# A change to a kernel

A Trainium2 kernel in Tile. Each change is traced through the code before it is run; then its result is given, and at the end why.

## The inputs

From the reference program:

~~~python
D_MODEL = 1024
BATCH = 1
SEQ = 512
DEPTH = 2
GRID_W = 64
CTX_LEN = 256
D_CONV = 512
CONV_K = 31
D_SSD = 512
SSD_HEADDIM = 64
SSD_HEADS = D_SSD // SSD_HEADDIM
SSD_GROUPS = 2
SSD_STATE = 128
SSD_CONV_K = 5
SSD_CHUNK = 128
D_BC = SSD_GROUPS * SSD_STATE
D_XBC = D_SSD + 2 * D_BC
D_MIX = D_CONV + D_SSD
D_IN = 2 * D_CONV + D_SSD + D_XBC + 2 * SSD_HEADS
MOE_GROUPS = 4
MOE_PER_GROUP = 4
N_EXPERTS = MOE_GROUPS * MOE_PER_GROUP
MOE_TOPK = 2
EXPERT_FF = 256
RMS_EPS = 1e-6
LN_EPS = 1e-5
kernel_name = "hymba_conformer_ssd_hmoe_prefix_dit"
_drawn_inputs = setup_inputs
def setup_inputs(seed: int = 0) -> dict:
    key = jax.random.key(seed)
    ks = iter(jax.random.split(key, 40))
    f32 = jnp.float32
    def nrm(shape, scale):
        return scale * jax.random.normal(next(ks), shape, f32)
    def gain(shape):
        return 1.0 + nrm(shape, 0.02)
    dt0 = jnp.exp(jax.random.uniform(next(ks), (DEPTH, 2, SSD_HEADS), f32,
                                     math.log(1e-3), math.log(1e-1)))
    return {
        "x": nrm((BATCH, SEQ, D_MODEL), 1.0),
        "c": nrm((BATCH, D_MODEL), 1.0),
        "ctx": nrm((BATCH, CTX_LEN, D_MODEL), 1.0),
        "c_ctx": nrm((D_MODEL,), 1.0),
        "w_ada": nrm((DEPTH, D_MODEL, 6 * D_MODEL), 0.5 * D_MODEL ** -0.5),
        "b_ada": nrm((DEPTH, 6 * D_MODEL), 0.02),
        "g_mix": gain((DEPTH, D_MODEL)),
        "g_ffn": gain((DEPTH, D_MODEL)),
        "w_in": nrm((DEPTH, D_MODEL, D_IN), D_MODEL ** -0.5),
        "conv_w": nrm((DEPTH, CONV_K, D_CONV), CONV_K ** -0.5),
        "conv_b": nrm((DEPTH, D_CONV), 0.02),
        "conv_ln_g": gain((DEPTH, D_CONV)),
        "conv_ln_b": nrm((DEPTH, D_CONV), 0.02),
        "ssd_conv_w": nrm((DEPTH, SSD_CONV_K, D_XBC), SSD_CONV_K ** -0.5),
        "ssd_conv_b": nrm((DEPTH, D_XBC), 0.02),
        "dt_bias": dt0 + jnp.log(-jnp.expm1(-dt0)),
        "a_log": jnp.log(jax.random.uniform(next(ks), (DEPTH, 2, SSD_HEADS), f32, 1.0, 16.0)),
        "d_skip": gain((DEPTH, SSD_HEADS)),
        "ssd_norm_g": gain((DEPTH, D_SSD)),
        "w_out": nrm((DEPTH, D_MIX, D_MODEL), D_MIX ** -0.5),
        "w_router_group": nrm((DEPTH, D_MODEL, MOE_GROUPS), D_MODEL ** -0.5),
        "b_router_group": nrm((DEPTH, MOE_GROUPS), 0.01),
        "w_router_expert": nrm((DEPTH, D_MODEL, N_EXPERTS), D_MODEL ** -0.5),
        "b_router_expert": nrm((DEPTH, N_EXPERTS), 0.01),
        "w_gate": nrm((DEPTH, N_EXPERTS, D_MODEL, EXPERT_FF), D_MODEL ** -0.5),
        "w_up": nrm((DEPTH, N_EXPERTS, D_MODEL, EXPERT_FF), D_MODEL ** -0.5),
        "w_down": nrm((DEPTH, N_EXPERTS, EXPERT_FF, D_MODEL), EXPERT_FF ** -0.5),
        "g_final": gain((D_MODEL,)),
    }
def setup_inputs(seed=0):
    import zlib
    import numpy as np
    out = dict(_drawn_inputs(seed))
    spreads = {}
    factors = {'ctx': 3.786,
     'c_ctx': 3.158,
     'g_mix': 3.989,
     'g_ffn': 3.431,
     'conv_b': 4.487,
     'conv_ln_g': 7.657,
     'conv_ln_b': 6.524,
     'ssd_conv_b': 4.738,
     'd_skip': 64.0,
     'ssd_norm_g': 6.37,
     'b_router_group': 8.0,
     'b_router_expert': 8.0,
     'g_final': 9.855}
    for name, (base, spread) in spreads.items():
        noise = np.random.default_rng([zlib.crc32(name.encode()), seed]).standard_normal(out[name].shape)
        drawn = base * np.exp(spread * noise) if base else spread * noise
        out[name] = jnp.asarray(drawn.astype(out[name].dtype))
    for name, factor in factors.items():
        out[name] = (out[name] * factor).astype(out[name].dtype)
    return out
~~~

## The kernel

This version passes the check below. Parts that the changes do not touch are left out, as marked.

~~~python
from contextlib import ExitStack
import concourse.bass as bass
import concourse.tile as tile
from concourse import mybir
from concourse.bass import ds
from concourse._compat import with_exitstack
F32 = mybir.dt.float32
F32R = mybir.dt.float32r
BF = mybir.dt.bfloat16
I32 = mybir.dt.int32
AF = mybir.ActivationFunctionType
OP = mybir.AluOpType
AX = mybir.AxisListType
PSUM = bass.MemoryType.PSUM
DRAM = bass.MemoryType.DRAM
P = 128
D = 1024
NL, NX = 512, 256
NT = NL + NX
K8 = 8
NE = 16
NH = 8
RMS_EPS = 1e-6
LN_EPS = 1e-5
EXTRA = (5, 1)
MAXOV = (11, 7)
def bcast(src, offset, ap):
    return bass.AP(tensor=src.tensor, offset=src.offset + offset, ap=ap)
@with_exitstack
def hybrid_kernel(ctx: ExitStack, tc: tile.TileContext, x, c, ctxt, c_ctx, w_ada, b_ada, g_mix, g_ffn,
                  w_in, conv_w, conv_b, conv_ln_g, conv_ln_b, ssd_conv_w, ssd_conv_b, dt_bias, a_log,
                  d_skip, ssd_norm_g, w_out, w_rg, b_rg, w_re, b_re, w_gate, w_up, w_down, g_final,
                  out, dbg=None, stop=None):
    nc = tc.nc
    dbg = dbg or (lambda *a: None)
    V, G, S, T = nc.vector, nc.gpsimd, nc.scalar, nc.tensor
    const = ctx.enter_context(tc.tile_pool(name="const", bufs=1))
    main = ctx.enter_context(tc.tile_pool(name="main", bufs=1))
    sml = ctx.enter_context(tc.tile_pool(name="sml", bufs=2))
    psum = ctx.enter_context(tc.tile_pool(name="psum", bufs=2, space=PSUM))
    dram = ctx.enter_context(tc.tile_pool(name="dram", bufs=1, space=DRAM))
    def mm_tile():
        return psum.tile([P, 1024], F32, name="mm")
    def tp_tile():
        return psum.tile([P, 512], F32, name="tp")
    def sm_tile():
        return psum.tile([P, 512], F32, name="sm")
    def load_x():
        t = main.tile([P, 6, D], F32, name="bigA")
        nc.sync.dma_start(out=t[:, 0:4, :], in_=x[0].rearrange("(c p) d -> p c d", p=P))
        nc.sync.dma_start(out=t[:, 4:6, :], in_=ctxt[0].rearrange("(c p) d -> p c d", p=P))
        return t
    start_stack = ExitStack()
    startp = start_stack.enter_context(tc.tile_pool(name="startp", bufs=1))
    crow = startp.tile([16, P], F32, name="crow")
    nc.sync.dma_start(out=crow[0:8, :], in_=c[0].rearrange("(k p) -> k p", p=P))
    nc.sync.dma_start(out=crow[8:16, :], in_=c_ctx.rearrange("(k p) -> k p", p=P))
    X = load_x()
    prow = startp.tile([120, P], F32, name="prow")
    for off, n, src in ((0, 8, conv_b), (8, 8, conv_ln_g), (16, 8, conv_ln_b), (24, 16, ssd_conv_b)):
        G.dma_start(out=prow[off:off + n, :], in_=src.rearrange("l (k p) -> (l k) p", p=P))
    G.dma_start(out=prow[40:120, :], in_=ssd_conv_w.rearrange("l t (k p) -> (l t k) p", p=P))
    cwrow = startp.tile([124, 2, P], F32, name="cwrow")
    G.dma_start(out=cwrow, in_=conv_w.rearrange("l t (k p) -> (t k) l p", p=P))
    dtb = const.tile([P, 2, 16], F32, name="dtb")
    G.dma_start(out=dtb.rearrange("p l e -> p (l e)"), in_=bcast(dt_bias, 0, [[0, P], [1, 32]]))
    alog = const.tile([P, 2, 16], F32, name="alog")
    G.dma_start(out=alog.rearrange("p l e -> p (l e)"), in_=bcast(a_log, 0, [[0, P], [1, 32]]))
    dsk = const.tile([P, 2, 8], F32, name="dsk")
    G.dma_start(out=dsk.rearrange("p l e -> p (l e)"), in_=bcast(d_skip, 0, [[0, P], [1, 16]]))
    rb = const.tile([P, 2, 20], F32, name="rb")
    G.dma_start(out=rb[:, :, 0:4], in_=bcast(b_rg, 0, [[0, P], [4, 2], [1, 4]]))
    G.dma_start(out=rb[:, :, 4:20], in_=bcast(b_re, 0, [[0, P], [16, 2], [1, 16]]))
    wr = const.tile([P, 2, K8, 32], F32, name="wr")
    V.memset(wr, 0.0)
    G.dma_start(out=wr[:, :, :, 0:4].rearrange("p l k e -> p (l k) e"),
                in_=w_rg.rearrange("l (k p) e -> p (l k) e", p=P))
    G.dma_start(out=wr[:, :, :, 4:20].rearrange("p l k e -> p (l k) e"),
                in_=w_re.rearrange("l (k p) e -> p (l k) e", p=P))
    ones = const.tile([P, P], F32, name="ones")
    V.memset(ones, 1.0)
    inv512 = const.tile([P, P], F32, name="inv512")
    V.memset(inv512, 1.0 / 512.0)
    def tri(name, pat, cm, op, dt=F32):
        t = const.tile([P, P], dt, name=name)
        G.affine_select(out=t, in_=ones, pattern=[[pat, P]], compare_op=op, fill=0.0, base=0,
                        channel_multiplier=cm)
        return t
    ident = tri("ident", 1, -1, OP.is_equal)
    LE = tri("LE", 1, -1, OP.is_ge)
    GE = tri("GE", -1, 1, OP.is_ge)
    GT = tri("GT", -1, 1, OP.is_gt)
    LT = tri("LT", 1, -1, OP.is_gt)
    LTb = const.tile([P, P], BF, name="LTb")
    V.tensor_copy(LTb, LT)
    onesb = const.tile([P, P], BF, name="onesb")
    V.memset(onesb, 1.0)
    sel8 = const.tile([P, 4, 2], F32, name="sel8")
    G.affine_select(out=sel8, in_=ones[:, 0:8].rearrange("p (j s) -> p j s", s=2),
                    pattern=[[-32, 4], [-1, 2]], compare_op=OP.is_equal, fill=0.0, base=0,
                    channel_multiplier=1)
    selsum = const.tile([P, 20], F32, name="selsum")
    tmp4 = startp.tile([P, 4, 20], F32, name="tmp4")
    G.affine_select(out=tmp4, in_=ones[:, 0:80].rearrange("p (j s) -> p j s", s=20),
                    pattern=[[-32, 4], [-1, 20]], compare_op=OP.is_equal, fill=0.0, base=0,
                    channel_multiplier=1)
    V.tensor_reduce(selsum, tmp4.rearrange("p j s -> p s j"), axis=AX.X, op=OP.add)
    iota128 = const.tile([P, P], F32, name="iota128")
    G.iota(iota128, pattern=[[1, P]], base=0, channel_multiplier=0, allow_small_or_imprecise_dtypes=True)
    tokid = const.tile([P, 6], F32, name="tokid")
    G.iota(tokid, pattern=[[P, 6]], base=0, channel_multiplier=1, allow_small_or_imprecise_dtypes=True)
    base16 = const.tile([P, 16], F32, name="base16")
    G.iota(base16, pattern=[[P, 16]], base=0, channel_multiplier=0, allow_small_or_imprecise_dtypes=True)
    zrow = const.tile([P, 8], F32, name="zrow")
    V.memset(zrow, 0.0)
    mhalf = const.tile([P, 8], F32, name="mhalf")
    V.memset(mhalf, -0.5)
    def columns(rows, n, name, pool=const):
        ps = sm_tile()
        T.transpose(ps[:, :n], rows, ident[:n, :n])
        t = pool.tile([P, n], F32, name=name)
        V.tensor_copy(t, ps[:, :n])
        return t
# ... lines 124 to 126 left out
    csil = startp.tile([P, 16], F32, name="csil")
    S.activation(csil, ccol, AF.Silu)
    cstat = const.tile([P, K8, 16, 2], F32, name="cstat")
    V.tensor_copy(cstat, csil.rearrange("p (s k) -> p k s", s=2)[:, :, None, :].to_broadcast([P, K8, 16, 2]))
    start_stack.close()
    adad = {}
    adaT = {}
    def ada_steps(l, t):
        bt = main.tile([P, 512], F32, name="ad", bufs=3)
        nc.sync.dma_start(out=bt, in_=bcast(b_ada, l * 6144 + t * 2048, [[512, 4], [0, 32], [1, 512]]))
        gm = None
        if t != 1:
            gm = main.tile([P, 512], F32, name="ad", bufs=3)
            lo = 64 if t == 0 else 0
            V.memset(gm[64 - lo:128 - lo, :], 1.0)
            src = g_mix if t == 0 else g_ffn
            nc.sync.dma_start(out=gm[lo:lo + 64, :], in_=bcast(src, l * D, [[512, 2], [0, 32], [1, 512]]))
            V.tensor_scalar(bt[lo:lo + 64, :], bt[lo:lo + 64, :], 1.0, None, op0=OP.add)
        ps = sm_tile()
        for k in range(K8):
            w = main.tile([P, 2048], F32, name="wraw", bufs=3)
            nc.sync.dma_start(out=w, in_=w_ada[l, k * P:(k + 1) * P, t * 2048:(t + 1) * 2048])
            for j in range(4):
                T.matmul(ps[32 * j:32 * j + 32, :], cstat[:, k].rearrange("p r s -> p (r s)"),
                         w[:, j * 512:(j + 1) * 512], start=(k == 0), stop=(k == K8 - 1))
            if k < K8 - 1:
                yield
        sb = bt
        V.tensor_add(sb, ps, bt)
        if gm is not None:
            V.tensor_mul(sb, sb, gm)
        if t == 0:
            ps = sm_tile()
            for cc in range(4):
                T.matmul(ps[:, cc * 8:cc * 8 + 8], sb[:, cc * P:(cc + 1) * P],
                         sel8.rearrange("p j s -> p (j s)"), start=True, stop=True)
            at = const.tile([P, 4, 4, 2], F32, name=f"adaT{l}")
            V.tensor_copy(at.rearrange("p c j s -> p (c j s)"), ps[:, 0:32])
            adaT[l] = at
        else:
            ad = dram.tile([P, 512], F32, name=f"ada{l}{t}")
            nc.scalar.dma_start(out=ad, in_=sb)
            adad[l, t] = ad
        yield
    queue = []
    def ada_fill(n):
        while n and queue:
            if next(queue[0], "end") == "end":
                queue.pop(0)
            else:
                n -= 1
    def shift1(l, k, s):
        return adaT[l][:, k % 4, k // 4, s:s + 1]
    def gain1(l, k, s):
        return adaT[l][:, k % 4, 2 + k // 4, s:s + 1]
    def row_bcast(l, t, jj, s):
        r = main.tile([P, 2, 512], F32, name="t4", bufs=8)
        ad = adad[l, t]
        nc.sync.dma_start(out=r, in_=bcast(ad, (64 * jj + s) * 512, [[0, P], [32 * 512, 2], [1, 512]]))
        return r.rearrange("p h f -> p (h f)")
    def rstd_of(ss, n, width, eps):
        ms = sml.tile([P, 8], F32, name="ms")
        V.tensor_scalar(ms[:, :n], ss[:, :n], 1.0 / width, eps, op0=OP.mult, op1=OP.add)
        r = sml.tile([P, 8], F32, name="rstd")
        G.tensor_tensor(r[:, :n], ms[:, :n], mhalf[:, :n], op=OP.pow)
        return r
    streams = ((0, 4, 0, NL, 0), (4, 6, NL, NT, 1))
    def sumsq(src, ss, i):
        junk = main.tile([P, D], F32, name="t4", bufs=8)
        S.activation(junk, src, AF.Square, accum_out=ss[:, i:i + 1])
    def quarters():
        return [main.tile([P, 4, NT], F32R, name="Hq", bufs=4) for _ in range(4)]
    def modulate(src, n, hi, lo, scale, bias, mode):
        t = main.tile([P, 512], F32, name="t4", bufs=8)
        if mode == 0:
            V.tensor_scalar(t[:, :n], src, scale, bias, op0=OP.mult, op1=OP.add)
        else:
            S.activation(t[:, :n], src, AF.Identity, scale=scale, bias=bias)
        S.copy(hi, t[:, :n])
        (G if mode == 2 else V).tensor_sub(lo, t[:, :n], hi)
    def norm_in(l, X):
        ss = sml.tile([P, 8], F32, name="ss")
        for c0, c1, t0, t1, s in streams:
            for i in range(c0, c1):
                sumsq(X[:, i, :], ss, i)
            r = rstd_of(ss[:, c0:c1], c1 - c0, D, RMS_EPS)
            for i in range(c0, c1):
                V.tensor_scalar(X[:, i, :], X[:, i, :], r[:, i - c0:i - c0 + 1], None, op0=OP.mult)
        raw = None
        if l == 0:
            st = ExitStack()
            raw = st.enter_context(tc.tile_pool(name="rawp", bufs=1)).tile([P, K8, NT], F32, name="raw")
            for c0, c1, t0, t1, s in streams:
                for k in range(K8):
                    ps = tp_tile()
                    for i in range(c0, c1):
                        T.transpose(ps[:, (i - c0) * P:(i - c0 + 1) * P], X[:, i, k * P:(k + 1) * P], ident)
                    (S.copy if k % 2 else V.tensor_copy)(raw[:, k, t0:t1], ps[:, :t1 - t0])
            for _ in ada_steps(0, 0):
                pass
        q = quarters()
        hh, hl = q[0:2], q[2:4]
        for c0, c1, t0, t1, s in streams if l else ((0, 0, 0, NT, 0),):
            for k in range(K8):
                for d0, d1, s in ((t0, t1, s),) if l else ((0, NL, 0), (NL, NT, 1)):
                    n = d1 - d0
                    if raw is None:
                        src = tp_tile()[:, :n]
                        for i in range(c0, c1):
                            T.transpose(src[:, (i - c0) * P:(i - c0 + 1) * P], X[:, i, k * P:(k + 1) * P], ident)
                        mode = k % 2
                    else:
                        src = raw[:, k, d0:d1]
                        mode = 2 if s else 0
                    modulate(src, n, hh[k // 4][:, k % 4, d0:d1], hl[k // 4][:, k % 4, d0:d1],
                             gain1(l, k, s), shift1(l, k, s), mode)
        if raw is not None:
            st.close()
        return (lambda k, a, b: hh[k // 4][:, k % 4, a:b]), (lambda k, a, b: hl[k // 4][:, k % 4, a:b])
    def load_w(src, c0, n, extra=None):
        kper = 8 if n == P else 4
        w = n + (0 if extra is None else 16)
        ts = []
        for k0 in range(0, K8, kper):
            t = main.tile([P, kper, w], F32, name="wp", bufs=2)
            r = src[k0 * P:(k0 + kper) * P]
            nc.sync.dma_start(out=t[:, :, :n], in_=r[:, c0:c0 + n].rearrange("(k p) n -> p k n", p=P))
            if extra is not None:
                nc.sync.dma_start(out=t[:, :, n:w],
                                  in_=r[:, extra:extra + 16].rearrange("(k p) n -> p k n", p=P))
            ts.append(t)
        return ts
    def split_w(raw, eng):
        parts = []
        kper = K8 // len(raw)
        for t in raw:
            hi = main.tile([P, kper, t.shape[2]], F32R, name="t4", bufs=8)
            lo = main.tile([P, kper, t.shape[2]], F32R, name="t4", bufs=8)
            S.copy(hi, t)
            eng.tensor_sub(lo, t, hi)
            parts.append((hi, lo))
        return [(lambda k, a, b, q=q: parts[k // kper][q][:, k % kper, a:b]) for q in range(2)]
    def mm3(dst, k, lh, ll, rh, rl):
        T.matmul(dst, lh, rh, start=(k == 0), stop=False)
        T.matmul(dst, lh, rl, start=False, stop=False)
        T.matmul(dst, ll, rh, start=False, stop=(k == K8 - 1))
    for l in range(2):
        last = l == 1
        hh, hl = norm_in(l, X)
        if l == 0:
            queue.extend(ada_steps(*lt) for lt in ((0, 1), (0, 2), (1, 0), (1, 1), (1, 2)))
        if stop == "norm":
            return
        mix_stack = ExitStack()
        mixp = mix_stack.enter_context(tc.tile_pool(name=f"mix{l}", bufs=1))
        xz = main.tile([P, 2, 6, 512], F32, name="bigA")
        xs, zs = xz[:, 0], xz[:, 1]
        BT = mixp.tile([P, 2, NT], F32, name="BT")
        CT = mixp.tile([P, 2, NT], F32, name="CT")
        vt = [mixp.tile([P, NT], F32, name=f"v{i}") for i in range(4)]
        def proj_T(wh, wl, full):
            ps = mm_tile()
            for k in range(K8):
                for t0, t1 in ((0, NL), (NL, NT))[:2 if full else 1]:
                    mm3(ps[:, t0:t1], k, wh(k, 0, P), wl(k, 0, P),
                        hh(k, t0, t1), hl(k, t0, t1))
            return ps
        ng = NL if last else NT
        wi = w_in[l]
        for i in range(4):
            wh, wl = split_w(load_w(wi, 512 + P * i, P), G)
            ps = proj_T(wh, wl, not last)
            S.activation(vt[i][:, :ng], ps[:, :ng], AF.Sigmoid)
            ada_fill(1)
            wh, wl = split_w(load_w(wi, P * i, P), G)
            ps = proj_T(wh, wl, not last)
            V.tensor_mul(vt[i][:, :ng], ps[:, :ng], vt[i][:, :ng])
            ada_fill(2)
        dtr = mixp.tile([P, 2, 6, 8], F32, name="dtr")
        for half in range(2):
            n = 272 if half == 0 else 256
            wh, wl = split_w(load_w(wi, 1024 + 256 * half, 256, extra=2560 if half == 0 else None), G)
            for i in range(6):
                if last and i >= 4 and half == 1:
                    continue
                only_dt = last and i >= 4
                a = 256 if only_dt else 0
                ps = tp_tile()
                for k in range(K8):
                    mm3(ps[:, a:n], k, hh(k, i * P, (i + 1) * P), hl(k, i * P, (i + 1) * P),
                        wh(k, a, n), wl(k, a, n))
                if not only_dt:
                    S.activation(zs[:, i, half * 256:half * 256 + 256], ps[:, 0:256], AF.Silu)
                if half == 0:
                    V.tensor_add(dtr[:, :, i, :], ps[:, 256:272].rearrange("p (d h) -> p d h", d=2),
                                 dtb[:, l].rearrange("p (d h) -> p d h", d=2))
            ada_fill(3)
        nch = 6
        dts = mixp.tile([P, 2, 6, 8], F32, name="dts")
        dA = mixp.tile([P, 2, 6, 8], F32, name="dA")
        f96 = lambda t: t.rearrange("p d c h -> p (d c h)")
        u = sml.tile([P, 96], F32, name="sp_u")
        den = sml.tile([P, 96], F32, name="sp_d")
        V.tensor_scalar(den, f96(dtr), -1.0, None, op0=OP.mult)
        V.tensor_tensor(den, den, f96(dtr), op=OP.min)
        S.activation(u, den, AF.Exp)
        V.tensor_scalar(den, u, 2.0, None, op0=OP.add)
        V.reciprocal(den, den)
        V.tensor_mul(u, u, den)
        s2 = sml.tile([P, 96], F32, name="sp_s")
        V.tensor_mul(s2, u, u)
        hn = sml.tile([P, 96], F32, name="sp_h")
        V.tensor_scalar(hn, s2, 2.0 / 17.0, 2.0 / 15.0, op0=OP.mult, op1=OP.add)
        for d in (13, 11, 9, 7, 5, 3, 1):
            V.tensor_mul(hn, hn, s2)
            V.tensor_scalar(hn, hn, 2.0 / d, None, op0=OP.add)
        V.tensor_mul(hn, hn, u)
        V.scalar_tensor_tensor(f96(dts), f96(dtr), 0.0, hn, op0=OP.max, op1=OP.add)
        av = sml.tile([P, 16], F32, name="av")
        S.activation(av, alog[:, l], AF.Exp)
        V.tensor_scalar(av, av, -1.0, None, op0=OP.mult)
        V.tensor_mul(dA, dts, av.rearrange("p (d h) -> p d h", d=2)[:, :, None, :].to_broadcast([P, 2, 6, 8]))
        ps = sm_tile()
        dAf, dAb = dA[:, 0].rearrange("p c h -> p (c h)"), dA[:, 1].rearrange("p c h -> p (c h)")
        for a, b, m, r in ((0, 48, LE, dAf), (48, 96, GE, dAb), (96, 144, GT, dAf), (144, 192, LT, dAb),
                           (192, 288, ones, f96(dA))):
            T.matmul(ps[:, a:b], m, r, start=True, stop=True)
        ex = mixp.tile([P, 3, 2, 6, 8], F32, name="ex")
        S.activation(ex.rearrange("p q d c h -> p (q d c h)"), ps[:, :288], AF.Exp)
        V.tensor_mul(ex[:, 1], ex[:, 1], dts)
        def t2_tile():
            return mixp.tile([P, 512], F32, name="t2", bufs=5)
        def hbc(t, d, c, n):
            return t[:, d, c, :, None].to_broadcast([P, NH, n])
        def hview(t):
            return t.rearrange("p (h q) -> p h q", h=NH)
        for ct in range(8):
            wh, wl = split_w(load_w(wi, 1536 + P * ct, P), G)
            full = not (last and ct >= 6)
            ps = proj_T(wh, wl, full)
            xpt = main.tile([P, 776], F32, name="t4", bufs=8)
            for a, b in ((0, 2), (514, 518), (774, 776)):
                G.memset(xpt[:, a:b], 0.0)
            S.copy(xpt[:, 2:514], ps[:, 0:512])
            n = 512
            if full:
                S.copy(xpt[:, 518:774], ps[:, 512:768])
                n = 772
            xa = main.tile([P, 772], F32, name="t4", bufs=8)
            for tap in range(5):
                col = pcol[:, 40 + (l * 5 + tap) * 8 + ct:41 + (l * 5 + tap) * 8 + ct]
                if tap == 0:
                    V.tensor_scalar(xa[:, :n], xpt[:, 0:n], col, None, op0=OP.mult)
                else:
                    V.scalar_tensor_tensor(xa[:, :n], xpt[:, tap:tap + n], col, xa[:, :n],
                                           op0=OP.mult, op1=OP.add)
            bcol = pcol[:, 24 + l * 8 + ct:25 + l * 8 + ct]
            segs = ((0, 512, 0), (512, 768, 516))[:2 if full else 1]
            for t0, t1, a0 in segs:
                if ct < 4:
                    dst = xa[:, a0:a0 + t1 - t0]
                elif ct < 6:
                    dst = BT[:, ct - 4, t0:t1]
                else:
                    dst = CT[:, ct - 6, t0:t1]
                S.activation(dst, xa[:, a0:a0 + t1 - t0], AF.Silu, bias=bcol)
                if ct < 4:
                    pt = tp_tile()
                    nch = (t1 - t0) // P
                    for q in range(nch):
# ... lines 397 to 401 left out
        def tapc(k, ct):
            return cwcol[l][:, k * 4 + ct:k * 4 + ct + 1]
        acc = mixp.tile([P, 4, NT], F32, name="acc")
        def conv_lat(ct, eng):
            src, dst = vt[ct], acc[:, ct]
            eng.tensor_scalar(dst[:, :NL], src[:, :NL], tapc(15, ct), None, op0=OP.mult)
            s3 = src[:, :NL].rearrange("p (r w) -> p r w", w=64)
            d3 = dst[:, :NL].rearrange("p (r w) -> p r w", w=64)
            for k in range(31):
# ... lines 411 to 416 left out
                else:
# ... lines 418 to 420 left out
                    da, sa = dst[:, b0 * 64:b1 * 64], src[:, (b0 + o) * 64:(b1 + o) * 64]
                eng.scalar_tensor_tensor(da, sa, tapc(k, ct), da, op0=OP.mult, op1=OP.add)
        def conv_ctx(ct, eng):
            src, dst = vt[ct], acc[:, ct]
            eng.tensor_scalar(dst[:, NL:NT], src[:, NL:NT], tapc(15, ct), None, op0=OP.mult)
            for k in range(31):
                o = k - 15
                if o == 0:
                    continue
                a0, a1 = NL + max(0, -o), NT - max(0, o)
                eng.scalar_tensor_tensor(dst[:, a0:a1], src[:, a0 + o:a1 + o], tapc(k, ct), dst[:, a0:a1],
                                         op0=OP.mult, op1=OP.add)
        for ct in range(4):
            conv_lat(ct, V)
            if not last:
                conv_ctx(ct, V)
        nt_chunks = ng // P
        for ct in range(4):
            V.tensor_scalar(acc[:, ct, :ng], acc[:, ct, :ng], pcol[:, 4 * l + ct:4 * l + ct + 1], None, op0=OP.add)
        sq = mixp.tile([P, NT], F32, name="v0")
# ... lines 441 to 447 left out
        sq2 = [mixp.tile([P, NT], F32, name=f"v{i}") for i in range(4)]
        for ct in range(4):
            S.activation(sq2[ct][:, :ng], acc[:, ct, :ng], AF.Square)
        for ct in (1, 2, 3):
# ... lines 452 to 460 left out
        for ct in range(4):
            S.activation(acc[:, ct, :ng], acc[:, ct, :ng], AF.Silu, scale=pcol[:, 8 + 4 * l + ct:9 + 4 * l + ct],
                         bias=pcol[:, 16 + 4 * l + ct:17 + 4 * l + ct])
        sng = main.tile([P, 512], F32, name="ad", bufs=3)
        nc.sync.dma_start(out=sng, in_=bcast(ssd_norm_g, l * 512, [[0, P], [1, 512]]))
        Sq = [main.tile([P, 3, 2, 512], F32, name="Hq", bufs=4) for _ in range(2)]
        St = {4: Sq[0][:, 0], 5: Sq[0][:, 1], 0: Sq[0][:, 2], 3: Sq[1][:, 0], 2: Sq[1][:, 1], 1: Sq[1][:, 2]}
        v4 = lambda t: t.rearrange("p d (h q) -> p d h q", h=NH)
        both = lambda t, c, n: t[:, :, c, :, None].to_broadcast([P, 2, NH, n])
        for c in (4, 5, 0, 3, 1, 2):
            xw = main.tile([P, 2, 512], F32, name="t4", bufs=8)
# ... lines 472 to 494 left out
        def prep(c):
            Vf = main.tile([P, NH, P], F32, name="t4", bufs=8)
            Vb = main.tile([P, NH, P], F32, name="t4", bufs=8)
# ... lines 498 to 506 left out
            E = main.tile([P, NH, P], F32, name="t4", bufs=8)
            S.activation(E.rearrange("p h q -> p (h q)"), ps, AF.Exp)
            Kf = main.tile([P, NH, P], F32, name="t4", bufs=8)
            Kb = main.tile([P, NH, P], F32, name="t4", bufs=8)
# ... lines 511 to 517 left out
        def fin(c, E):
            Y = t2_tile()
# ... lines 520 to 522 left out
            for d in dirs:
                H = St[prev[d][c]][:, d]
                for g in range(2):
                    T.matmul(pf[:, d * 512 + g * 256:d * 512 + (g + 1) * 256], CT[:, g, c * P:(c + 1) * P],
                             H[:, g * 256:(g + 1) * 256], start=True, stop=True)
            for i, d in enumerate(dirs):
                t = t2_tile()
                V.tensor_mul(hview(t), hview(pf[:, d * 512:(d + 1) * 512]), hbc(ex[:, 0], d, c, 64))
# ... lines 531 to 544 left out
            ss = sml.tile([P, 8], F32, name="ss")
# ... lines 546 to 554 left out
        mss = [main.tile([P, 4, NT], F32R, name="Hq", bufs=4) for _ in range(2)]
        order = (1, 2, 0, 3) if last else (4, 5, 1, 2, 0, 3)
        ada_fill(99)
        E = prep(order[0])
        for i, c in enumerate(order):
            En = prep(order[i + 1]) if i + 1 < len(order) else None
            fin(c, E)
            E = En
        mcv = [main.tile([P, 4, NT], F32R, name="Hq", bufs=4) for _ in range(2)]
        for ct in range(4):
            S.copy(mcv[0][:, ct, :ng], acc[:, ct, :ng])
            (V if ct % 2 else G).tensor_sub(mcv[1][:, ct, :ng], acc[:, ct, :ng], mcv[0][:, ct, :ng])
        mh = lambda k, a, b: (mcv, mss)[k // 4][0][:, k % 4, a:b]
        ml = lambda k, a, b: (mcv, mss)[k // 4][1][:, k % 4, a:b]
        mix_stack.close()
        if stop == f"mix{l}":
            return
        moe_stack = ExitStack()
        moep = moe_stack.enter_context(tc.tile_pool(name=f"moe{l}", bufs=1))
        nchk = 4 if last else 6
        ntok = nchk * P
        E_x, M_x = EXTRA[l], MAXOV[l]
        nblk = NE + M_x
        nst = (NE + E_x) * P
        h2d = dram.tile([ntok, D], F32, name=f"h2d{l}")
        ysl = dram.tile([nst + 1, D], F32, name=f"ysl{l}")
        nc.sync.dma_start(out=ysl[nst:nst + 1, :].rearrange("o (p k) -> (o p) k", p=P), in_=zrow)
        X1 = main.tile([P, 6, D], F32, name="bigA")
        if not last:
            nc.sync.dma_start(out=X1[:, 0:4, :], in_=x[0].rearrange("(c p) d -> p c d", p=P))
            nc.sync.dma_start(out=X1[:, 4:6, :], in_=ctxt[0].rearrange("(c p) d -> p c d", p=P))
        else:
            nc.sync.dma_start(out=X1[:, 0:4, :], in_=xsave)
        act_streams = streams[:1 if last else 2]
        rows = [row_bcast(l, 1, 0, st[4]) for st in act_streams]
        for n4 in range(4):
            wh, wl = split_w(load_w(w_out[l], 256 * n4, 256), G)
            cs = slice(256 * n4, 256 * n4 + 256)
            for c0, c1, t0, t1, s in act_streams:
                for i0 in range(c0, c1, 2):
                    ps = sm_tile()
                    for i in range(i0, i0 + 2):
                        d = ps[:, (i - i0) * 256:(i - i0 + 1) * 256]
                        for k in range(K8):
                            mm3(d, k, mh(k, i * P, (i + 1) * P), ml(k, i * P, (i + 1) * P), wh(k, 0, 256), wl(k, 0, 256))
                    t = main.tile([P, 2, 256], F32, name="t4", bufs=8)
                    V.tensor_mul(t, ps.rearrange("p (c f) -> p c f", c=2),
                                 rows[s][:, None, cs].to_broadcast([P, 2, 256]))
                    V.tensor_add(X1[:, i0:i0 + 2, cs], X1[:, i0:i0 + 2, cs], t)
        dbg(f"x1_{l}", X1[:, :ng // P], F32)
        if stop == f"wout{l}":
            return
        h2q = [main.tile([P, 4, NT], F32, name="Hq", bufs=4) for _ in range(2)]
        for c0, c1, t0, t1, s in act_streams:
            gr = row_bcast(l, 2, 0, s)
            sr = row_bcast(l, 1, 1, s)
            for i in range(c0, c1):
                ss = sml.tile([P, 8], F32, name="ss")
                sumsq(X1[:, i, :], ss, 0)
                r = rstd_of(ss, 1, D, RMS_EPS)
                h2 = main.tile([P, D], F32, name="t4", bufs=8)
                V.scalar_tensor_tensor(h2, X1[:, i, :], r[:, 0:1], gr, op0=OP.mult, op1=OP.mult)
                V.tensor_add(h2, h2, sr)
                nc.scalar.dma_start(out=h2d[i * P:(i + 1) * P, :], in_=h2)
                for h in range(2):
                    pt = tp_tile()
                    for k in range(4):
                        T.transpose(pt[:, k * P:(k + 1) * P], h2[:, (4 * h + k) * P:(4 * h + k + 1) * P], ident)
                    S.copy(h2q[h][:, :, i * P:(i + 1) * P], pt.rearrange("p (k t) -> p k t", k=4))
        pl = mm_tile()
        for kk in range(2):
            for t0, t1 in ((0, NL), (NL, NT))[:1 if last else 2]:
                for j in range(4):
                    T.matmul(pl[32 * j:32 * j + 32, t0:t1], wr[:, l, kk * 4 + j, :], h2q[kk][:, j, t0:t1],
                             start=(kk == 0), stop=(kk == 1))
        lp = main.tile([P, NT], F32, name="t4", bufs=8)
        V.tensor_copy(lp[:, :ntok], pl[:, :ntok])
        pg = sm_tile()
        for i in range(nchk):
            T.matmul(pg[:, i * 20:(i + 1) * 20], lp[:, i * P:(i + 1) * P], selsum, start=True, stop=True)
        def rt(name, *shape, dt=F32):
            return moep.tile([P, *shape], dt, name=name)
        C = nchk
        lg = rt("lg", C, 20)
        V.tensor_add(lg, pg[:, :C * 20].rearrange("p (c e) -> p c e", c=C), rb[:, l, None, :].to_broadcast([P, C, 20]))
        L4, L16 = lg[:, :, 0:4], lg[:, :, 4:20]
        def bc4(t, n=4):
            return t[:, :, None].to_broadcast([P, C, n])
        def first_onehot(vals, mx, name):
            eq = rt(name + "e", C, 4)
            V.tensor_tensor(eq, vals, bc4(mx), op=OP.is_equal)
            for j in range(1, 4):
                V.tensor_max(eq[:, :, j], eq[:, :, j], eq[:, :, j - 1])
            oh = rt(name, C, 4)
            V.tensor_copy(oh[:, :, 0], eq[:, :, 0])
            V.tensor_sub(oh[:, :, 1:4], eq[:, :, 1:4], eq[:, :, 0:3])
            return oh
# ... lines 652 to 683 left out
        OH = rt("OH", 2, C, 16)
        for q, o in enumerate((oh1, oh2)):
            V.tensor_mul(OH[:, q].rearrange("p c (g e) -> p c g e", g=4), ohg[:, :, :, None].to_broadcast([P, C, 4, 4]),
                         o[:, :, None, :].to_broadcast([P, C, 4, 4]))
# ... lines 688 to 698 left out
        R = rt("R", C, 16)
# ... lines 700 to 715 left out
        SL = rt("SL", C, 16)
# ... lines 717 to 720 left out
        slot = rt("slot", 2, C)
        V.tensor_reduce(slot, OH, axis=AX.X, op=OP.add)
# ... lines 723 to 725 left out
        V.tensor_scalar(slotc, slot, float(nst), None, op0=OP.min)
# ... lines 727 to 732 left out
        RK = [main.tile([P, C, P], F32, name="t4", bufs=8) for q in range(2)]
# ... lines 734 to 736 left out
        BO = rt("BO", 2 * C, nblk, 2)
# ... lines 738 to 753 left out
        eb = moep.tile([1, M_x + 1], F32, name="eb")
        ebc = moep.tile([1, M_x, 16], F32, name="ebc")
# ... lines 756 to 760 left out
        ebi = moep.tile([1, M_x + 1], I32, name="ebi")
        V.tensor_copy(ebi, eb)
        idxd = dram.tile([M_x, P], I32, name=f"idxd{l}")
        cwd = dram.tile([M_x, P], F32, name=f"cwd{l}")
        ebd = dram.tile([M_x, 1], I32, name=f"ebd{l}")
# ... lines 766 to 777 left out
        def load_expert(e, kind):
            if kind == 0:
                ts = [moep.tile([P, 6144], F32, name="we", bufs=1)]
            elif kind == 1:
                ts = [main.tile([P, 3072], F32, name="Hq", bufs=4) for _ in range(2)]
            else:
                ts = [main.tile([P, 2048], F32, name="wraw", bufs=3) for _ in range(3)]
            srcs = [w[l][e] if isinstance(e, int) else w[l][ds(e, 1)].rearrange("a r f -> (a r) f")
                    for w in (w_gate, w_up, w_down)]
            srcs = [sr.rearrange("(p k) f -> p k f", p=P) for sr in srcs]
            W = []
            for j, (sr, nk) in enumerate(zip(srcs, (8, 8, 2))):
                f = 2048 // nk
                parts = []
                if kind == 1:
                    h = nk // 2
                    for q in range(2):
                        v = ts[q][:, j * 1024:(j + 1) * 1024].rearrange("p (k f) -> p k f", k=h)
                        nc.sync.dma_start(out=v, in_=sr[:, q * h:(q + 1) * h, :])
                        parts += [v[:, k, :] for k in range(h)]
                else:
                    t = ts[0][:, j * 2048:(j + 1) * 2048] if kind == 0 else ts[j]
                    v = t.rearrange("p (k f) -> p k f", k=nk)
                    nc.sync.dma_start(out=v, in_=sr)
                    parts = [v[:, k, :] for k in range(nk)]
                W.append(parts)
            return W
        def gather(icol):
            xg = main.tile([P, D], F32, name="t4", bufs=8)
            G.indirect_dma_start(out=xg, out_offset=None, in_=h2d,
                                 in_offset=bass.IndirectOffsetOnAxis(ap=icol, axis=0))
            return xg
        def turn(xg):
            xT = main.tile([P, K8, P], F32, name="t4", bufs=8)
            xg3 = xg.rearrange("t (p k) -> t k p", k=K8)
            for h in range(2):
                pt = tp_tile()
                for k in range(4):
                    T.transpose(pt[:, k * P:(k + 1) * P], xg3[:, 4 * h + k, :], ident)
                (S.copy if h else V.tensor_copy)(xT[:, 4 * h:4 * h + 4, :], pt.rearrange("p (k t) -> p k t", k=4))
            return xT
        def up(w, xT, wcol):
            ph = sm_tile()
            for q in range(2):
                for k in range(K8):
                    T.matmul(ph[:, q * 256:(q + 1) * 256], xT[:, k, :], w[q][k], start=(k == 0), stop=(k == K8 - 1))
            hid = main.tile([P, 512], F32, name="ad", bufs=3)
            S.activation(hid[:, 0:256], ph[:, 0:256], AF.Silu)
            V.scalar_tensor_tensor(hid[:, 0:256], hid[:, 0:256], wcol, ph[:, 256:512], op0=OP.mult, op1=OP.mult)
            return hid
        def turn_hid(hid):
            pt = sm_tile()
            h3 = hid[:, 0:256].rearrange("t (p k) -> t k p", k=2)
            for k in range(2):
                T.transpose(pt[:, k * P:(k + 1) * P], h3[:, k, :], ident)
            V.tensor_copy(hid[:, 256:512], pt[:, 0:256])
            return hid[:, 256:512].rearrange("p (k t) -> p k t", k=2)
        def down(w, hT, dst):
            py = mm_tile()
            for h in range(2):
                for k in range(2):
                    T.matmul(py[:, h * 512:(h + 1) * 512], hT[:, k, :], w[2][k][:, h * 512:(h + 1) * 512],
                             start=(k == 0), stop=(k == 1))
            y = main.tile([P, D], F32, name="t4", bufs=8)
            V.tensor_copy(y[:, 0:512], py[:, 0:512])
            S.copy(y[:, 512:1024], py[:, 512:1024])
            if dst is not None:
                nc.scalar.dma_start(out=dst, in_=y)
            return y
        nb = NE + E_x
        ws, hids = {}, {}
        def fetch(b):
            if b < NE:
                e = b
            else:
                e = nc.sync.value_load(ebi[0:1, b - NE:b - NE + 1], min_val=0, max_val=NE - 1)
            ws[b] = load_expert(e, (0, 1, 1, 2)[b % 4])
            return gather(idx[:, b:b + 1])
        xT = turn(fetch(0))
        for b in range(nb):
            xg = fetch(b + 1) if b + 1 < nb else None
            hids[b] = up(ws[b], xT, cw[:, b:b + 1])
            hT = turn_hid(hids[b - 1]) if b else None
            if xg is not None:
                xT = turn(xg)
            if b:
                down(ws[b - 1], hT, ysl[(b - 1) * P:b * P, :])
        down(ws[nb - 1], turn_hid(hids[nb - 1]), ysl[(nb - 1) * P:nb * P, :])
        nrun = nc.values_load(ebi[0:1, M_x:M_x + 1], min_val=E_x, max_val=M_x)
        grow = [row_bcast(l, 2, 1, st[4]) for st in act_streams]
        with tc.For_i(E_x, nrun) as i:
            ic = moep.tile([P, 1], I32, name="icl")
            nc.sync.dma_start(out=ic, in_=idxd[ds(i, 1)].rearrange("a p -> p a"))
            wc = moep.tile([P, 1], F32, name="wcl")
            nc.sync.dma_start(out=wc, in_=cwd[ds(i, 1)].rearrange("a p -> p a"))
            ec = moep.tile([1, 1], I32, name="ecl")
            nc.sync.dma_start(out=ec, in_=ebd[ds(i, 1)])
            e = nc.sync.value_load(ec[0:1, 0:1], min_val=0, max_val=NE - 1)
            w = load_expert(e, 0)
            y = down(w, turn_hid(up(w, turn(gather(ic[:, 0:1])), wc[:, 0:1])), None)
            icf = moep.tile([P, 1], F32, name="icf")
            V.tensor_copy(icf, ic)
            for c0, c1, t0, t1, s in act_streams:
                for j in range(c0, c1):
                    pick = moep.tile([P, P], F32, name="pick")
                    V.tensor_scalar(pick, iota128, icf[:, 0:1], float(-j * P), op0=OP.subtract, op1=OP.is_equal)
                    py = mm_tile()
                    for h in range(2):
                        T.matmul(py[:, h * 512:(h + 1) * 512], pick, y[:, h * 512:(h + 1) * 512], start=True, stop=True)
                    t = main.tile([P, D], F32, name="t4", bufs=8)
                    V.tensor_mul(t, py, grow[s])
                    V.tensor_add(X1[:, j, :], X1[:, j, :], t)
        for c0, c1, t0, t1, s in act_streams:
            for i in range(c0, c1):
                ya = main.tile([P, D], F32, name="t4", bufs=8)
                yb = main.tile([P, D], F32, name="t4", bufs=8)
                for q, t in enumerate((ya, yb)):
                    G.indirect_dma_start(out=t, out_offset=None, in_=ysl,
                                         in_offset=bass.IndirectOffsetOnAxis(ap=slotc[:, q, i:i + 1], axis=0))
                V.tensor_add(ya, ya, yb)
                V.tensor_mul(ya, ya, grow[s])
                V.tensor_add(X1[:, i, :], X1[:, i, :], ya)
        dbg(f"x2_{l}", X1[:, :ng // P], F32)
# ... lines 901 to 903 left out
        X = X1
        if not last:
            xsave = dram.tile([NL, D], F32, name="xsave")
            xsave = xsave.rearrange("(c p) d -> p c d", p=P)
            nc.scalar.dma_start(out=xsave, in_=X[:, 0:4, :])
    gf = main.tile([P, D], F32, name="t4", bufs=8)
    nc.sync.dma_start(out=gf, in_=bcast(g_final, 0, [[0, P], [1, D]]))
    ss = sml.tile([P, 8], F32, name="ss")
    for i in range(4):
        sumsq(X[:, i, :], ss, i)
    r = rstd_of(ss, 4, D, RMS_EPS)
    for i in range(4):
        o = main.tile([P, D], F32, name="t4", bufs=8)
        V.scalar_tensor_tensor(o, X[:, i, :], r[:, i:i + 1], gf, op0=OP.mult, op1=OP.mult)
        nc.sync.dma_start(out=out[0, i * P:(i + 1) * P, :], in_=o)
_INS = ["x", "c", "ctx", "c_ctx", "w_ada", "b_ada", "g_mix", "g_ffn", "w_in", "conv_w", "conv_b",
        "conv_ln_g", "conv_ln_b", "ssd_conv_w", "ssd_conv_b", "dt_bias", "a_log", "d_skip", "ssd_norm_g",
        "w_out", "w_router_group", "b_router_group", "w_router_expert", "b_router_expert",
        "w_gate", "w_up", "w_down", "g_final"]
_OUTS = [((1, 512, 1024), "float32")]
def kernel(**inputs):
# ... lines 925 to 931 left out
    for name in _INS:
        a = _np.ascontiguousarray(inputs[name])
        arrays[f"in_{name}_dram"] = a
        args.append(nc.dram_tensor(f"in_{name}_dram", a.shape, _mybir.dt.from_np(a.dtype), kind="ExternalInput").ap())
    for i, (shape, dtype) in enumerate(_OUTS):
        dt = _mybir.dt.from_np(_np.dtype(dtype))
        args.append(nc.dram_tensor(f"out_{i}_dram", shape, dt, kind="ExternalOutput").ap())
    with _tile.TileContext(nc, schedule_with_timeline_sim=True) as tc:
        hybrid_kernel(tc, *args)
    r = _run(nc, [arrays], core_ids=[0])
    got = tuple(r.results[0][f"out_{i}_dram"] for i in range(len(_OUTS)))
    return got[0]
~~~

## The check

Each version is built for the chip and then run in the instruction-level simulator with its race detector on. The run must end, and the outputs must be finite and agree with the reference within bounds. A version can fail by a data race, a semaphore race, a deadlock, NaN or inf, wrong values, a read of memory that it has not written, or a refusal by the build. The simulator fills memory that was never written with NaN and refuses most reads of bytes that still belong to an earlier tile. Tile gives a tile its slot at its first write; tiles of one tag take their slots in the order in which the code first writes them, while other ready work may be reordered; a deadlock over slots is found when the kernel is built.

## Change 1, to the kernel above

~~~diff
--- before.py
+++ after.py
@@ -179,11 +179,12 @@
         return adaT[l][:, k % 4, k // 4, s:s + 1]
     def gain1(l, k, s):
         return adaT[l][:, k % 4, 2 + k // 4, s:s + 1]
-    def row_bcast(l, t, jj, s):
-        r = main.tile([P, 2, 512], F32, name="t4", bufs=8)
-        ad = adad[l, t]
-        nc.sync.dma_start(out=r, in_=bcast(ad, (64 * jj + s) * 512, [[0, P], [32 * 512, 2], [1, 512]]))
-        return r.rearrange("p h f -> p (h f)")
+    def row_bcast(l, *which):
+        r = main.tile([P, 2, 2, 512], F32, name="wraw", bufs=3)
+        for i, (t, jj, s) in enumerate(which):
+            nc.sync.dma_start(out=r[:, i], in_=bcast(adad[l, t], (64 * jj + s) * 512,
+                                                     [[0, P], [32 * 512, 2], [1, 512]]))
+        return [r[:, i].rearrange("p h f -> p (h f)") for i in range(len(which))]
     def rstd_of(ss, n, width, eps):
         ms = sml.tile([P, 8], F32, name="ms")
         V.tensor_scalar(ms[:, :n], ss[:, :n], 1.0 / width, eps, op0=OP.mult, op1=OP.add)
@@ -266,6 +267,16 @@
             eng.tensor_sub(lo, t, hi)
             parts.append((hi, lo))
         return [(lambda k, a, b, q=q: parts[k // kper][q][:, k % kper, a:b]) for q in range(2)]
+    def weights(reqs, eng):
+        raw = [load_w(*reqs[0])]
+        nxt = None
+        for i in range(len(reqs)):
+            cur = nxt if nxt is not None else split_w(raw.pop(0), eng)
+            nxt = None
+            if i + 1 < len(reqs):
+                raw.append(load_w(*reqs[i + 1]))
+                nxt = split_w(raw.pop(0), eng)
+            yield cur
     def mm3(dst, k, lh, ll, rh, rl):
         T.matmul(dst, lh, rh, start=(k == 0), stop=False)
         T.matmul(dst, lh, rl, start=False, stop=False)
@@ -293,19 +304,25 @@
             return ps
         ng = NL if last else NT
         wi = w_in[l]
+        reqs = []
         for i in range(4):
-            wh, wl = split_w(load_w(wi, 512 + P * i, P), G)
+            reqs += [(wi, 512 + P * i, P), (wi, P * i, P)]
+        reqs += [(wi, 1024, 256, 2560), (wi, 1280, 256)]
+        reqs += [(wi, 1536 + P * ct, P) for ct in range(8)]
+        stream = weights(reqs, G)
+        for i in range(4):
+            wh, wl = next(stream)
             ps = proj_T(wh, wl, not last)
             S.activation(vt[i][:, :ng], ps[:, :ng], AF.Sigmoid)
             ada_fill(1)
-            wh, wl = split_w(load_w(wi, P * i, P), G)
+            wh, wl = next(stream)
             ps = proj_T(wh, wl, not last)
             V.tensor_mul(vt[i][:, :ng], ps[:, :ng], vt[i][:, :ng])
             ada_fill(2)
         dtr = mixp.tile([P, 2, 6, 8], F32, name="dtr")
         for half in range(2):
             n = 272 if half == 0 else 256
-            wh, wl = split_w(load_w(wi, 1024 + 256 * half, 256, extra=2560 if half == 0 else None), G)
+            wh, wl = next(stream)
             for i in range(6):
                 if last and i >= 4 and half == 1:
                     continue
@@ -361,7 +378,7 @@
         def hview(t):
             return t.rearrange("p (h q) -> p h q", h=NH)
         for ct in range(8):
-            wh, wl = split_w(load_w(wi, 1536 + P * ct, P), G)
+            wh, wl = next(stream)
             full = not (last and ct >= 6)
             ps = proj_T(wh, wl, full)
             xpt = main.tile([P, 776], F32, name="t4", bufs=8)
@@ -586,9 +603,10 @@
         else:
             nc.sync.dma_start(out=X1[:, 0:4, :], in_=xsave)
         act_streams = streams[:1 if last else 2]
-        rows = [row_bcast(l, 1, 0, st[4]) for st in act_streams]
+        rows = row_bcast(l, *[(1, 0, st[4]) for st in act_streams])
+        stream = weights([(w_out[l], 256 * n4, 256) for n4 in range(4)], G)
         for n4 in range(4):
-            wh, wl = split_w(load_w(w_out[l], 256 * n4, 256), G)
+            wh, wl = next(stream)
             cs = slice(256 * n4, 256 * n4 + 256)
             for c0, c1, t0, t1, s in act_streams:
                 for i0 in range(c0, c1, 2):
@@ -597,7 +615,7 @@
                         d = ps[:, (i - i0) * 256:(i - i0 + 1) * 256]
                         for k in range(K8):
                             mm3(d, k, mh(k, i * P, (i + 1) * P), ml(k, i * P, (i + 1) * P), wh(k, 0, 256), wl(k, 0, 256))
-                    t = main.tile([P, 2, 256], F32, name="t4", bufs=8)
+                    t = main.tile([P, 2, 256], F32, name="ad", bufs=3)
                     V.tensor_mul(t, ps.rearrange("p (c f) -> p c f", c=2),
                                  rows[s][:, None, cs].to_broadcast([P, 2, 256]))
                     V.tensor_add(X1[:, i0:i0 + 2, cs], X1[:, i0:i0 + 2, cs], t)
@@ -606,8 +624,7 @@
             return
         h2q = [main.tile([P, 4, NT], F32, name="Hq", bufs=4) for _ in range(2)]
         for c0, c1, t0, t1, s in act_streams:
-            gr = row_bcast(l, 2, 0, s)
-            sr = row_bcast(l, 1, 1, s)
+            gr, sr = row_bcast(l, (2, 0, s), (1, 1, s))
             for i in range(c0, c1):
                 ss = sml.tile([P, 8], F32, name="ss")
                 sumsq(X1[:, i, :], ss, 0)
@@ -864,7 +881,7 @@
                 down(ws[b - 1], hT, ysl[(b - 1) * P:b * P, :])
         down(ws[nb - 1], turn_hid(hids[nb - 1]), ysl[(nb - 1) * P:nb * P, :])
         nrun = nc.values_load(ebi[0:1, M_x:M_x + 1], min_val=E_x, max_val=M_x)
-        grow = [row_bcast(l, 2, 1, st[4]) for st in act_streams]
+        grow = row_bcast(l, *[(2, 1, st[4]) for st in act_streams])
         with tc.For_i(E_x, nrun) as i:
             ic = moep.tile([P, 1], I32, name="icl")
             nc.sync.dma_start(out=ic, in_=idxd[ds(i, 1)].rearrange("a p -> p a"))
~~~

### Trace

1. Hunks in order.
- `row_bcast` now fills one `[P, 2, 2, 512]` F32 tile of tag `wraw` (3 slots) for one or two rows, instead of one `t4` tile per row.
- New generator `weights`: loads and splits request i+1 before yielding request i. Touches `wp` (2 slots) and `t4` (8 slots).
- `reqs` lists 18 requests of `w_in[l]`. Four call sites take `next(stream)`.
- The `w_out` loop uses `weights`, `rows` comes from the new `row_bcast`, and `t` moves from `t4` to `ad` (3 slots).
- `gr, sr` share one `wraw` tile. `grow` is one `wraw` tile.

2. Sizes. The new `r` is 2·2·512·4 = 8192 B per partition, equal to `w` of `[P, 2048]` F32 under `wraw`. The new `t` is 2·256·4 = 2048 B, equal to `bt` under `ad`. No tag grows. The DMA into `r[:, i]` has shape [P, 2, 512], as the source pattern `[[0, P], [32 * 512, 2], [1, 512]]` gives.

3. Request order. `reqs` gives 512+128i and then 128i, then `(wi, 1024, 256, 2560)`, `(wi, 1280, 256)`, then 1536+128ct. These match the old arguments in the old order, and the fourth item lands on `extra`. Count: 8 + 2 + 8 = 18 requests and 18 `next(stream)` calls. The first `next` splits R0 and R1 and yields R0. The last finds `i + 1 < len(reqs)` false and yields `nxt`.

4. Tiles per request. For n = 128, `kper` = 8: one `wp` tile, two `t4` tiles (hi, lo). For n = 256, `kper` = 4: two `wp` tiles, four `t4` tiles. Each `t4` tile lives until the last matmul of its request.

5. Can `wp` block? A `wp` tile is freed after `S.copy(hi, t)` and `eng.tensor_sub(lo, t, hi)`. The code splits each load straight after issuing it, so `wp` waits only on `t4` slots for hi and lo. The question moves to `t4`.

6. `t4` in the first loop. At entry the `junk` tiles have no reader and the `modulate` tiles have readers that depend on no later weight, so they drain. `ada_steps` uses `ad`, `wraw` and `sm`, no `t4`. Yielding R0 to R6 holds 2 + 2 = 4. Yielding R7 holds R7 (2) and R8 (4), 6 of 8.

7. `t4` in the `half` loop. Yielding R8 needs R8 (4) + R9 (4) = 8. R7's two tiles must be free first. Their readers are the matmuls of `proj_T`, already written, needing only `hh`, `hl` and an `mm` slot. So 8 of 8 is reached without a cycle. Does the body allocate `t4`? It uses `tp_tile()`, `zs`, `dtr` and `ada_fill(3)`, so it does not. Yielding R9 needs two slots for R10, freed when R8's matmuls end; R8's data was written earlier. The softplus block uses `sml` and `mixp`.

8. `t4` in the `ct` loop. At ct = 0: R10 (2), R11 (2), `xpt`, `xa` = 6, with R9 released by earlier matmuls. At ct = 3, write order is R14 hi, lo, then `xpt`, `xa` of ct = 3, while `xpt`, `xa` of ct = 2 drain through readers written earlier: at most 8, and each wait points backwards. At ct = 7 no prefetch: 4. Lines 397 to 401 are left out and are not relied on.

9. `w_out` loop, `t4`. Each request is n = 256, so the first `next` takes W0 (4) + W1 (4) = 8. Does anything else need `t4` while they live? `rows` is now `wraw` and `t` is now `main.tile([P, 2, 256], F32, name="ad", bufs=3)`; those two moves close it. At n4 = 1, W2's four tiles wait on W0's matmuls. Those need `sm` slots (2), freed by `V.tensor_mul(t, ps..., rows[s]...)`, which needs an `ad` slot and no `t4`. At n4 = 3 only W3 is live. Is an earlier `t4` tile still live? Everything from the mixer is read before `mix_stack.close()` by code that does not wait on `w_out`; parts of `prep` and `fin` are left out.

10. `ad` in that loop. `ada_fill(99)` empties the queue before `prep`, so every `bt` and `gm` has its last reader written. `sng` has no printed reader after the mixer. Each `t` is written, read by `V.tensor_add(X1..., t)` and released, so one free slot suffices. The operands stay: one PSUM input, one SBUF input, SBUF output.

11. `wraw` for `rows`, `gr`, `sr`. The ada `w` tiles are done after `ada_fill(99)`. `rows` takes one slot until the end of the `w_out` loop. Layer 0 then takes one per stream: 1 + 2 = 3 at most. All readers precede the expert phase. `gr` = (2, 0, s) and `sr` = (1, 1, s) keep their old meaning; `adad[l, 1]` and `adad[l, 2]` are written in `ada_steps`.

12. Unwritten half. For `last`, `which` has one entry in the calls for `rows` and `grow`, and `r[:, 1]` of those tiles is never written. The return builds views for `range(len(which))` only, and `act_streams` has s = 0 only, so `rows[0]` and `grow[0]` are the only reads.

13. `grow` against `load_expert` kind 2, which takes all three `wraw` slots. Kind 2 is b % 4 = 3: layer 0 has nb = 21 (b = 3, 7, 11, 15, 19), layer 1 has nb = 17 (b = 3 to 15). `grow` is written after the final `down`, so it follows all of them in write order and waits only for a tile whose matmul readers come earlier. Inside `For_i` the call is `load_expert(e, 0)`, tag `we`, so nothing competes with `grow`. The move also leaves `t4` two slots freer in the loop.

14. Next layer. `grow` of layer 0 is last read by `V.tensor_mul(ya, ya, grow[s])`. In layer 1 the queue is empty, and the next `wraw` write is `rows`. No cycle crosses the layer.

15. Does `ada_fill` timing change? The calls stay where they were. The prefetch DMAs on `nc.sync` move ahead of ada DMAs in code order. A prefetch waiting on `wp` waits on splits, which wait on matmuls of an earlier request, and none of those needs an ada tile.

16. Weighing. No explicit semaphores are added, values are the same weights split the same way, and space is unchanged. The riskiest spots are the two 8-of-8 occupancies of `t4` (steps 7 and 9), where a slot deadlock at build would be the first fault. The `w_out` one is closed by the line moving `t` to `name="ad"` and by `row_bcast` using `wraw`. The forecast is a pass.

Verdict before the run: it passes the check (chance of passing: 77 in 100).

### Result

The version passed the check.

## Why change 1 passed

A near version deadlocked:

~~~text
DeadlockException: Deadlock detected!
Tile wraw_4215 (needed by I-4218, InstDMACopy from kernel.py::818) is waiting for a slot of tag 'wraw' (without tag= or offset=, a tile's tag is its name) of pool 'main' (bufs=3); all of that tag's slots are held by wraw_3989, wraw_3990, wraw_3991.
Tile t4_2887 (needed by I-2889, InstTensorCopy from kernel.py::265) is waiting for a slot of tag 't4' (without tag= or offset=, a tile's tag is its name) of pool 'main' (bufs=8); all of that tag's slots are held by t4_2863, t4_2865, t4_2871, t4_2872, t4_2875, t4_2876, t4_2883, t4_2884.
[cut]
~~~

From that version to this one (the hunks that bear on the fault; 2 others are left out):

~~~diff
--- before.py
+++ after.py
@@ -180,9 +180,10 @@
     def gain1(l, k, s):
         return adaT[l][:, k % 4, 2 + k // 4, s:s + 1]
-    def row_bcast(l, t, jj, s):
-        r = main.tile([P, 2, 512], F32, name="t4", bufs=8)
-        ad = adad[l, t]
-        nc.sync.dma_start(out=r, in_=bcast(ad, (64 * jj + s) * 512, [[0, P], [32 * 512, 2], [1, 512]]))
-        return r.rearrange("p h f -> p (h f)")
+    def row_bcast(l, *which):
+        r = main.tile([P, 2, 2, 512], F32, name="wraw", bufs=3)
+        for i, (t, jj, s) in enumerate(which):
+            nc.sync.dma_start(out=r[:, i], in_=bcast(adad[l, t], (64 * jj + s) * 512,
+                                                     [[0, P], [32 * 512, 2], [1, 512]]))
+        return [r[:, i].rearrange("p h f -> p (h f)") for i in range(len(which))]
     def rstd_of(ss, n, width, eps):
         ms = sml.tile([P, 8], F32, name="ms")
@@ -603,5 +604,5 @@
             nc.sync.dma_start(out=X1[:, 0:4, :], in_=xsave)
         act_streams = streams[:1 if last else 2]
-        rows = [row_bcast(l, 1, 0, st[4]) for st in act_streams]
+        rows = row_bcast(l, *[(1, 0, st[4]) for st in act_streams])
         stream = weights([(w_out[l], 256 * n4, 256) for n4 in range(4)], G)
         for n4 in range(4):
@@ -615,5 +616,5 @@
                         for k in range(K8):
                             mm3(d, k, mh(k, i * P, (i + 1) * P), ml(k, i * P, (i + 1) * P), wh(k, 0, 256), wl(k, 0, 256))
-                    t = main.tile([P, 2, 256], F32, name="t4", bufs=8)
+                    t = main.tile([P, 2, 256], F32, name="ad", bufs=3)
                     V.tensor_mul(t, ps.rearrange("p (c f) -> p c f", c=2),
                                  rows[s][:, None, cs].to_broadcast([P, 2, 256]))
~~~

The tight place is the `w_out` loop. Each request has n = 256, so `split_w` takes four `t4` tiles, and `weights` writes the next request's four before yielding: 8 of 8 slots.

The rule comes from the code and Tile's write order within a tag: a tile needed to release the first request cannot queue behind the prefetch.

In the near version `rows` took two `t4` slots in layer 0, the first request four and the second two. That fits the eight holders in the message, so `t4_2887` is likely the second request's third tile, at `S.copy(hi, t)`. `t`, also `t4`, came later in write order and got no slot. `V.tensor_mul(t, ps...)` therefore never freed the two `sm` slots, the third `i0` group could not run, and the first request was never released. The wait of `wraw_4215` is likely an expert load stalled downstream.

The line `t = main.tile([P, 2, 256], F32, name="ad", bufs=3)` breaks this cycle; the passing version also moved `rows`, and the move of `t` alone was not run. Moving only `rows` to `wraw` would still leave 8 of 8 and no slot for `t` (not run). The original kernel had both under `t4` but no prefetch: 2 + 4 + 1 = 7.

The deadlock was found at build, so no program existed. The pass settles nothing about the chip.

The trace in hindsight. Step 9 decided it: it counted 4 + 4 = 8 `t4` slots and followed the release through `sm` and `ad`. It credited the moves of `rows` and `t` together without showing that the move of `t` is the one the cycle depends on.

Step 13 is false in "two slots freer in the loop" for layer 1: `act_streams` has one entry there, so one slot. Step 4 is false in saying each `t4` tile lives until the last matmul of its request: for n = 256 the first hi, lo pair holds k = 0 to 3 and is last read at k = 3 of the last group.

Steps 8, 9 and 10 rested on left-out lines, among them the readers of `xa` for ct < 4, the readers in `prep` and `fin` of the `t4` tiles of `prep`, and the reader of `sng`. Step 8 is therefore false in saying that lines 397 to 401 are not relied on. The pass settles these and both 8-of-8 occupancies for this build.

To carry over. When a change prefetches tiles into a shared pool tag, count the tag's live tiles at the fullest point in write order. Then, where these fill all the tag's slots, check that no tile needed to release the current ones, directly or through a PSUM slot, is written later under that same tag.
